# A change to a kernel

A Trainium2 kernel in Tile. Each change is traced through the code before it is run; then its result is given, and at the end why.

## The inputs

From the reference program:

~~~python
D_MODEL = 1024
BATCH = 1
SEQ = 2048
DEPTH = 1
DEC_BATCH = 8
DEC_SEQ = 8
PAST_LEN = 16384
PAGE_SIZE = 128
D_MIX = 2 * D_MODEL
W_POOL = D_MIX // 2
W_LRU = D_MIX - W_POOL
POOL_WINDOWS = (2, 4, 8, 16)
N_POOL_GROUPS = 4
POOL_GROUP = W_POOL // N_POOL_GROUPS
POOL_BUF = 15
LRU_HEADS = 8
LRU_HEAD_DIM = W_LRU // LRU_HEADS
CONV_WIDTH = 4
CONV_BUF = CONV_WIDTH - 1
LRU_C = 8.0
NORM_EPS = 1e-6
D_IN = 2 * W_POOL + 2 * W_LRU
kernel_name = "hymba_pool_rglru_decoder_step"
_drawn_inputs = setup_inputs
def setup_inputs(seed: int = 0) -> dict:
    key = jax.random.key(seed)
    ks = jax.random.split(key, 20)
    f32 = jnp.float32
    a0 = jax.random.uniform(ks[15], (DEPTH, W_LRU), f32, 0.9, 0.999)
    a_base = a0 ** (1.0 / LRU_C)
    return {
        "x_prompt": jax.random.normal(ks[0], (BATCH, SEQ, D_MODEL), f32),
        "x_sample": jax.random.normal(ks[1], (DEC_BATCH, DEC_SEQ, D_MODEL), f32),
        "state_pool": jax.random.normal(ks[2], (DEPTH, DEC_BATCH, POOL_BUF, W_POOL), f32),
        "state_conv": jax.random.normal(ks[3], (DEPTH, DEC_BATCH, CONV_BUF, W_LRU), f32),
        "state_lru": 0.5 * jax.random.normal(ks[4], (DEPTH, DEC_BATCH, W_LRU), f32),
        "norm_pre": 1.0 + 0.1 * jax.random.normal(ks[5], (DEPTH, D_MODEL), f32),
        "norm_post": 1.0 + 0.1 * jax.random.normal(ks[6], (DEPTH, D_MODEL), f32),
        "w_in": jax.random.normal(ks[7], (DEPTH, D_MODEL, D_IN), f32) * D_MODEL ** -0.5,
        "pool_w": jax.random.normal(ks[8], (DEPTH, N_POOL_GROUPS, POOL_GROUP, POOL_GROUP), f32) * POOL_GROUP ** -0.5,
        "pool_scale": 1.0 + 0.1 * jax.random.normal(ks[9], (DEPTH, W_POOL), f32),
        "conv_w": jax.random.normal(ks[10], (DEPTH, CONV_WIDTH, W_LRU), f32) * CONV_WIDTH ** -0.5,
        "conv_b": 0.02 * jax.random.normal(ks[11], (DEPTH, W_LRU), f32),
        "lru_wa": jax.random.normal(ks[12], (DEPTH, LRU_HEADS, LRU_HEAD_DIM, LRU_HEAD_DIM), f32) * LRU_HEAD_DIM ** -0.5,
        "lru_ba": 0.02 * jax.random.normal(ks[13], (DEPTH, W_LRU), f32),
        "lru_wx": jax.random.normal(ks[14], (DEPTH, LRU_HEADS, LRU_HEAD_DIM, LRU_HEAD_DIM), f32) * LRU_HEAD_DIM ** -0.5,
        "lru_bx": 0.02 * jax.random.normal(ks[16], (DEPTH, W_LRU), f32),
        "lru_lam": jnp.log(a_base) - jnp.log1p(-a_base),
        "w_out": jax.random.normal(ks[17], (DEPTH, D_MIX, D_MODEL), f32) * D_MIX ** -0.5,
    }
def setup_inputs(seed=0):
    import zlib
    import numpy as np
    out = dict(_drawn_inputs(seed))
    spreads = {}
    factors = {'lru_ba': 8.0, 'lru_bx': 7.673}
    for name, (base, spread) in spreads.items():
        noise = np.random.default_rng([zlib.crc32(name.encode()), seed]).standard_normal(out[name].shape)
        drawn = base * np.exp(spread * noise) if base else spread * noise
        out[name] = __import__('jax').numpy.asarray(drawn.astype(out[name].dtype))
    for name, factor in factors.items():
        out[name] = (out[name] * factor).astype(out[name].dtype)
    return out
~~~

## The kernel

This version passes the check below. Parts that the changes do not touch are left out, as marked.

~~~python
import math
from contextlib import ExitStack
import numpy as np
import concourse.bass as bass
import concourse.tile as tile
from concourse import mybir
from concourse._compat import with_exitstack
F32 = mybir.dt.float32
F32R = mybir.dt.float32r
I32 = mybir.dt.int32
AF = mybir.ActivationFunctionType
ALU = mybir.AluOpType
P = 128
D = 1024
KT = D // P
T_P = 2048
N_S, S_S = 8, 8
T_ALL = T_P + N_S * S_S
CW = 426
CHUNKS = [(s, min(s + CW, T_ALL)) for s in range(0, T_ALL, CW)]
NCH = len(CHUNKS)
LAST = NCH - 1
XO = 16
XR = [(s - (XO if e == T_ALL else 0), e) for s, e in CHUNKS]
assert all(b - a <= CW for a, b in XR)
PW = T_P - CHUNKS[LAST][0]
PB = 15
CB = 3
# ... lines 29 to 35 stand in the diff
NH = 8
NBLK = 16
EPS = 1e-6
LOG2E = 1.4426950408889634
LN2_HI = 0.693359375
LN2_LO = -2.12194440e-4
ROUND = 12582912.0
PIECE = 512
# ... lines 44 to 51 stand in the diff
MS_AT = 7
@with_exitstack
def hymba_kernel(
# ... lines 55 to 62 left out
    w_out: bass.AP,
# ... lines 64 to 72 left out
):
    nc = tc.nc
    sb = ctx.enter_context(tc.tile_pool(name="sb", bufs=1))
    ps = ctx.enter_context(tc.tile_pool(name="ps", bufs=4, space=bass.MemoryType.PSUM))
    def t_tile(name, dtype=F32):
        return sb.tile([P, TW], dtype, tag="t", bufs=T_BUFS, name=name)
    def e_tile(name):
        return sb.tile([P, EW], F32, tag="e", bufs=E_BUFS, name=name)
    def raw_tile(name):
        return sb.tile([P, 512], F32, tag="raw", bufs=RAW_BUFS, name=name)
    def half_tile(name, dtype=F32R):
        return sb.tile([P, 2, 4 * P], dtype, tag="whl", bufs=8, name=name)
    def z_psum(name):
        return ps.tile([P, 512], F32, tag="z", bufs=4, name=name)
    def s_psum(name):
        return ps.tile([P, 512], F32, tag="s", bufs=4, name=name)
    def split(hi, lo, src, hi_eng, lo_eng):
        if hi_eng is nc.scalar:
            hi_eng.copy(out=hi, in_=src)
        else:
            hi_eng.tensor_copy(out=hi, in_=src)
        lo_eng.tensor_tensor(out=lo, in0=src, in1=hi.bitcast(F32), op=ALU.subtract)
# ... lines 95 to 108 left out
    def softplus4():
        lam = parT[:, C_LAM:C_LAM + NH]
        V = nc.vector
# ... lines 112 to 114 left out
        V.tensor_scalar(out=m, in0=lam, scalar1=-1.0, scalar2=0.0, op0=ALU.mult, op1=ALU.max)
        V.scalar_tensor_tensor(out=z, in0=lam, scalar=-1.0, in1=lam, op0=ALU.mult, op1=ALU.max)
        V.tensor_scalar(out=n, in0=z, scalar1=LOG2E, scalar2=126.0, op0=ALU.mult, op1=ALU.min)
        V.tensor_scalar(out=n, in0=n, scalar1=ROUND, scalar2=-ROUND, op0=ALU.add, op1=ALU.add)
        V.scalar_tensor_tensor(out=r, in0=n, scalar=LN2_HI, in1=z, op0=ALU.mult, op1=ALU.subtract)
        V.scalar_tensor_tensor(out=r, in0=n, scalar=LN2_LO, in1=r, op0=ALU.mult, op1=ALU.add)
        V.tensor_scalar(out=r, in0=r, scalar1=-1.0, scalar2=None, op0=ALU.max)
        V.tensor_scalar(out=q, in0=r, scalar1=1.0 / math.factorial(8), scalar2=None, op0=ALU.mult)
        for i in range(7, 0, -1):
            V.scalar_tensor_tensor(out=q, in0=q, scalar=1.0 / math.factorial(i), in1=r, op0=ALU.add, op1=ALU.mult)
        V.tensor_scalar(out=n, in0=n, scalar1=-1.0, scalar2=127.0, op0=ALU.mult, op1=ALU.add)
        V.tensor_copy(out=n8, in_=n)
        V.tensor_scalar(out=n8, in0=n8, scalar1=23, scalar2=None, op0=ALU.logical_shift_left)
        V.scalar_tensor_tensor(out=e, in0=q, scalar=1.0, in1=n8.bitcast(F32), op0=ALU.add, op1=ALU.mult)
        V.tensor_scalar(out=q, in0=e, scalar1=2.0, scalar2=None, op0=ALU.add)
        V.reciprocal(out=q, in_=q)
        V.tensor_tensor(out=e, in0=e, in1=q, op=ALU.mult)
        V.tensor_tensor(out=r, in0=e, in1=e, op=ALU.mult)
        V.tensor_scalar(out=q, in0=r, scalar1=1.0 / 15, scalar2=None, op0=ALU.mult)
        for i in range(6, 0, -1):
            V.scalar_tensor_tensor(out=q, in0=q, scalar=1.0 / (2 * i + 1), in1=r, op0=ALU.add, op1=ALU.mult)
        V.scalar_tensor_tensor(out=q, in0=q, scalar=1.0, in1=e, op0=ALU.add, op1=ALU.mult)
        V.scalar_tensor_tensor(out=q, in0=q, scalar=2.0, in1=m, op0=ALU.mult, op1=ALU.add)
        V.tensor_scalar(out=lam4, in0=q, scalar1=4.0, scalar2=None, op0=ALU.mult)
    mixed = tc.dram_tile([P, NBLK, T_ALL], F32, name="mixed")
    def load_w(blk):
        t = []
        for h in range(2):
            r = raw_tile(f"wr{blk}_{h}")
            nc.sync.dma_start(out=r, in_=w_in[blk, :, 512 * h:512 * (h + 1)])
            t.append(half_tile(f"w{blk}_{h}"))
            split(t[h][:, 0, :], t[h][:, 1, :], r, nc.scalar, nc.gpsimd)
        return t
    def load_small(src, n, name):
        r = raw_tile(name + "r")
        nc.sync.dma_start(out=r[:, :n], in_=src)
        return split_small(r, n, name)
    def split_small(r, n, name):
# ... lines 153 to 158 stand in the diff
    xraw = [None] * NCH
    def load_x(c, k0, k1):
        lo, hi = XR[c]
        W = hi - lo
        if xraw[c] is None:
            xraw[c] = half_slot(f"xr{c}", F32)
        dst = xraw[c][:, k0 * W:k1 * W].rearrange("p (k t) -> p k t", t=W)
        return nc.sync.dma_start(out=dst, in_=xt[:, k0:k1, lo:hi])
    def x_part(c, k):
        lo, hi = XR[c]
        W = hi - lo
        if xraw[c] is not None:
            return xraw[c][:, k * W:(k + 1) * W]
        t = raw_tile(f"x{c}_{k}")[:, :W]
        nc.sync.dma_start(out=t, in_=xt[:, k, lo:hi])
        return t
    def mean_sq(c, acc):
        ms = s_psum(f"ms{c}")[:, :XR[c][1] - XR[c][0]]
        nc.tensor.matmul(ms, lhsT=ones, rhs=acc, start=True, stop=True)
        return ms
    def rsqrt_table(ms, r, preload=True):
        if preload:
            nc.scalar.preload_act_table_set("natural_log_exp_and_others")
        nc.scalar.activation(out=r, in_=ms, func=AF.Ln, scale=1.0 / D, bias=epsT)
        nc.scalar.activation(out=r, in_=r, func=AF.Exp, scale=-0.5)
    def rsqrt_newton(acc, ms, r):
        V = nc.vector
        V.scalar_tensor_tensor(out=acc, in0=ms, scalar=D * EPS, in1=r, op0=ALU.add, op1=ALU.mult)
        V.scalar_tensor_tensor(out=acc, in0=acc, scalar=-0.5 / D, in1=r, op0=ALU.mult, op1=ALU.mult)
        V.scalar_tensor_tensor(out=r, in0=acc, scalar=1.5, in1=r, op0=ALU.add, op1=ALU.mult)
    def normalise(c, r, lo_engs, squares={}):
        W = XR[c][1] - XR[c][0]
        if xn[c] is None:
            xn[c] = half_slot(f"xh{c}", F32R), half_slot(f"xl{c}", F32R)
        los = []
        def lo():
            if los:
                p, src = los.pop(0)
                lo_part(c, p, src, lo_engs[p.start // W * len(lo_engs) // KT])
        for k in range(KT):
            src = x_part(c, k)
            last = nc.vector.scalar_tensor_tensor(
                out=src, in0=src, scalar=col(C_NP, k), in1=r, op0=ALU.mult, op1=ALU.mult)
            n = 1 if xraw[c] is None or (c == 1 and k < 2) else 2
            if n == 1 or k % 2:
                k0 = k + 1 - n
                if n == 2:
                    src = xraw[c][:, k0 * W:(k + 1) * W]
# ... lines 207 to 215 left out
        eng.tensor_tensor(out=xn[c][1][:, p], in0=src, in1=xn[c][0][:, p].bitcast(F32), op=ALU.subtract)
# ... lines 217 to 221 left out
    def z_k(out, w, c, k, ext=False):
        W = XR[c][1] - XR[c][0]
        o = 0 if ext or c < LAST else XO
        wh, wl = w_k(w, k)
# ... lines 226 to 229 left out
    def z_matmul(w, c, name, ext=False):
        lo, hi = XR[c] if ext else CHUNKS[c]
# ... lines 232 to 237 left out
        for i, (wh, wl, ah, al) in enumerate(terms):
# ... lines 239 to 243 left out
    def hist_tile(name):
        return sb.tile([P, 16], F32, tag="hist", bufs=4, name=name)
    def pool_evac(blk, j, c, Z, hist, rs):
        E = e_tile(f"e{blk}_{c}")
        W = CHUNKS[c][1] - CHUNKS[c][0]
# ... lines 249 to 274 left out
    def pool_window(blk, g, c, E):
        w = WINDOWS[g]
        L = PB + CW if c < LAST else PB + PW + N_S * SP_ST
        src, sh = E, 1
        cur = None
        while sh < w:
            dst = (t_tile if g == 0 and c < LAST else e_tile)(f"s{blk}_{c}_{sh}")
            last = 2 * sh == w
            first = PB if last else 2 * sh - 1
# ... lines 284 to 286 left out
            src, sh = dst, 2 * sh
        S = src
        d = t_tile(f"d{blk}_{c}")
        W = CHUNKS[c][1] - CHUNKS[c][0]
# ... lines 291 to 317 left out
    def pool_mm(g, c, ds, sgs, pw):
        Ys = []
        for j in range(2):
            Y = s_psum(f"y{2 * g + j}_{c}")[:, :CHUNKS[c][1] - CHUNKS[c][0]]
# ... lines 322 to 324 left out
            Ys.append(Y)
        return Ys
    def pool_out(g, c, sgs, Ys):
        lo, hi = CHUNKS[c]
        for j in range(2):
# ... lines 330 to 332 left out
            stores.append(nc.sync.dma_start(out=mixed[:, blk, lo:hi], in_=sgs[j]))
    def load_pw(g):
        return load_small(pool_w[g], 512, f"pw{g}")
    def fold_load(g, q):
        r = raw_tile(f"wt{g}_{q}")
        nc.sync.dma_start(out=r, in_=w_pt[g, q])
        h = sb.tile([P, EW], F32R, tag="e", bufs=E_BUFS, name=f"wth{g}_{q}")[:, :512]
        l = sb.tile([P, 512], F32R, tag="raw", bufs=RAW_BUFS, name=f"wtl{g}_{q}")
        split(h, l, r, nc.scalar, nc.gpsimd)
        return h, l
    def fold_mm(g, q, hr, pw):
        F = s_psum(f"f{g}_{q}")
# ... lines 345 to 347 left out
                (hr[0][:, o[i]:o[i] + P], hr[1][:, o[i]:o[i] + P],
                 pw[:, 0, 256 * i:256 * (i + 1)], pw[:, 1, 256 * i:256 * (i + 1)]) for i in range(2)])
        t = wA[q]
# ... lines 351 to 356 stand in the diff
            nc.sync.dma_start(out=r, in_=w_in[blk, :, 512 * h:512 * (h + 1)])
            split(t[h][:, 0, :], t[h][:, 1, :], r, nc.scalar, nc.gpsimd)
    def pool_direct(g, c, ds, sgs):
        lo, hi = CHUNKS[c]
        for j in range(2):
# ... lines 362 to 364 left out
            stores.append(nc.sync.dma_start(out=mixed[:, blk, lo:hi], in_=sgs[j]))
    def pool_tail(g, c, ds, sgs, pw):
        pool_out(g, c, sgs, pool_mm(g, c, ds, sgs, pw))
    def conv_stage(b, c, U, hist):
        W = CHUNKS[c][1] - CHUNKS[c][0]
        E = e_tile(f"u{b}_{c}")
        n = W if c < LAST else W_LRU_LAST
        if c < LAST:
            nc.scalar.copy(out=E[:, CB:CB + W], in_=U)
        else:
            nc.scalar.copy(out=E[:, CB:CB + PW], in_=U[:, :PW])
            nc.scalar.copy(
# ... lines 377 to 385 left out
        xs = e_tile(f"xs{b}_{c}")[:, :n]
        nc.scalar.activation(
            out=xs, in_=U if c < LAST else E[:, CB:CB + n], func=AF.Identity,
# ... lines 389 to 411 left out
        I = s_psum(f"i{b}_{c}")[:, :n]
# ... lines 413 to 443 left out
    def lru_out(b, c, h, sg):
        lo, hi = CHUNKS[c]
        W = hi - lo
        if c < LAST:
            nc.gpsimd.tensor_tensor(out=sg, in0=sg, in1=h, op=ALU.mult)
        else:
# ... lines 450 to 453 left out
            s3 = sg[:, PW:W].rearrange("p (s t) -> p s t", t=S_S)
            nc.gpsimd.tensor_tensor(out=s3, in0=s3, in1=seq8(h, PW, SC_ST, CB, S_S), op=ALU.mult)
    def lru_store(s):
        b, c = STEPS[s]
        lo, hi = CHUNKS[c]
        nc.sync.dma_start(out=mixed[:, 8 + b, lo:hi], in_=S[s]["sg"])
    V, G, A = nc.vector, nc.gpsimd, nc.scalar
# ... lines 461 to 471 left out
        (eng.copy if eng is A else eng.tensor_copy)(out=wt[b][h][:, 0, :], in_=w_src(b, h))
    def w_lo(b, h, eng):
        eng.tensor_tensor(out=wt[b][h][:, 1, :], in0=w_src(b, h), in1=wt[b][h][:, 0, :].bitcast(F32), op=ALU.subtract)
# ... lines 475 to 477 left out
        V.tensor_scalar(out=xg[k], in0=x_part(0, k), scalar1=col(C_NP, k), scalar2=None, op0=ALU.mult)
    def x_hi(k):
        A.copy(out=xn[0][0][:, k * CW:(k + 1) * CW], in_=xg[k])
    def x_lo(k, eng):
        p = slice(k * CW, (k + 1) * CW)
        eng.tensor_tensor(out=xn[0][1][:, p], in0=xg[k], in1=xn[0][0][:, p].bitcast(F32), op=ALU.subtract)
    sqt = {}
    def square(c, k0, k1):
        A.activation(out=sqt[c][:, k0 * CW:k1 * CW], in_=xraw[c][:, k0 * CW:k1 * CW], func=AF.Square)
    def fold(c, eng, acc, ns):
        W = XR[c][1] - XR[c][0]
# ... lines 489 to 496 left out
    with tc.manual_schedule():
# ... lines 498 to 560 left out
        for eng, o in ((G, 0), (V, half)):
# ... lines 562 to 602 left out
        def sums(c, eng):
            acc = t_tile(f"xa{c}")[:, :XR[c][1] - XR[c][0]]
# ... lines 605 to 619 left out
        SQUARES = {3: (0, 1), 5: (2, 3)}
# ... lines 621 to 626 left out
        LO_ENGS = {2: [V], 3: [V, G, V, G], 4: [V, G]}
        for c in range(1, NCH):
            n = c + 1 if c < LAST else None
            W = CHUNKS[c][1] - CHUNKS[c][0]
# ... lines 631 to 640 left out
            def rsqrt():
                ms = mean_sq(n, accs[n])
# ... lines 643 to 659 left out
            else:
# ... lines 661 to 666 left out
                if c == 2:
                    add_parts()
                    parts = [square_part(k) for k in range(4, KT)]
                    add_parts()
                if n and c not in WIN_LATE:
                    ds.append(pool_window(0, 0, c, E[0]))
                for k in range(KT):
# ... lines 674 to 678 left out
            if n:
                last = normalise(n, r, LO_ENGS[n], SQUARES if c == 1 else {})
            if c == 1:
                silus()
            while len(ds) < 2:
                ds.append(pool_window(len(ds), 0, c, E[len(ds)]))
# ... lines 685 to 689 left out
            Zg.append(gate(1))
# ... lines 691 to 693 left out
            if c == 2:
                normalise(0, r0, [G])
# ... lines 696 to 698 left out
                pool_out(0, c, sgs, Ys)
            pend = (0, c, ds, sgs, pw0)
    for q in range(1, 4):
# ... lines 702 to 710 stand in the diff
                for j in range(2):
                    blk = 2 * g + j
                    Z = z_matmul(wA[2 * j:2 * j + 2] if c == LAST else wA + [j], c, f"v{blk}_{c}", c == LAST)
                    if c == LAST and g + 1 == NG:
                        wv.append(load_w(16 + 8 * j))
                    E, prevE[j] = pool_evac(blk, j, c, Z, prevE[j], None)
                    ds.append(pool_window(blk, g, c, E))
            def gate_blocks():
                for j in range(2):
# ... lines 720 to 723 left out
                    sg = t_tile(f"sg{blk}_{c}")[:, :W]
                    nc.scalar.activation(out=sg, in_=Z, func=AF.Silu)
                    sgs.append(sg)
# ... lines 727 to 744 left out
    late = sb.tile([P, LATE], F32, tag="late", bufs=1, name="late")
# ... lines 746 to 748 left out
    ol = late[:, 472:544].rearrange("p (b t) -> p b t", b=NH)
    with tc.issue_after(stores[-1].ins):
        nc.sync.dma_start(out=stc, in_=st_conv)
# ... lines 752 to 804 stand in the diff
            nc.sync.dma_start(out=r, in_=w_in[blk, :, 512 * h:512 * (h + 1)])
            return r
        def work(r, lo_eng):
            t = half_tile(f"w{blk}_{h}")
            box.setdefault(blk, []).append(t)
            split(t[:, 0, :], t[:, 1, :], r, nc.scalar, lo_eng)
        return load, work
    def gate_w_job(b):
        def load():
            r = raw_tile(f"lw{b}")[:, :256]
            nc.sync.dma_start(out=r, in_=lru_w[b])
            return r
        def work(r, lo_eng):
# ... lines 818 to 829 stand in the diff
        js = [[], [], [], [], []]
        if b == 0:
            js[0].append(gate_w_job(0))
        if b + 1 < NH:
            js[0].append(gate_w_job(b + 1))
            js[1].append(w_job(17 + b, 0, w_box))
            js[2].append(w_job(17 + b, 1, w_box))
# ... lines 837 to 862 stand in the diff
        b, c = STEPS[s]
        t = S[s]
        t["h"], t["nh"] = lru_scan(b, c, *t["rgv"], S[s - 1]["nh"] if c else None)
# ... lines 866 to 868 left out
    def gate_sg(s):
        b, c = STEPS[s]
        W = CHUNKS[c][1] - CHUNKS[c][0]
        sg = t_tile(f"lsg{b}_{c}")[:, :W]
        nc.scalar.activation(out=sg, in_=S[s]["G"], func=AF.Sigmoid)
        S[s]["sg"] = sg
    def gate_sg_mul(s):
        nc.vector.tensor_tensor(out=S[s]["sg"], in0=S[s]["sg"], in1=S[s]["G"], op=ALU.mult)
    def recip(s):
        v = S[s]["rgv"][2]
        nc.vector.reciprocal(out=v, in_=v)
    def gates(s):
        b, c = STEPS[s]
        t = S[s]
        R, I = gate_matmuls(b, c, *t["x"])
        t["rgv"] = lru_gates(b, c, t["xs"], R, I)
    lws = None
    V, G = nc.vector, nc.gpsimd
    def sqrt(s):
        r = S[s]["rgv"][0]
        nc.scalar.activation(out=r, in_=r, func=AF.Sqrt)
    with tc.manual_schedule():
        for s, (b, c) in enumerate(STEPS):
            t = S[s] = {}
            last_b = b == NH - 1
# ... lines 894 to 900 stand in the diff
                lws = sb.tile([P, 2, 512], F32R, tag="sw", bufs=1, name="lws")
            if s % 2 == 0:
                for i in range(max(s - 3, 0), s - 1):
                    sqrt(i)
            if s >= 3:
                tail_scan(s - 3)
# ... lines 907 to 916 stand in the diff
            t["nh_u"], t["xs"] = conv_stage(b, c, U, S[s - 1]["nh_u"] if c else None)
            if s >= 1:
                gates(s - 1)
                recip(s - 1)
            t["x"] = conv_split(b, c, t["xs"])
# ... lines 922 to 1047 stand in the diff
_OUTS = [
    ((T_ALL, D), "float32"),
    ((8, P, N_S + 1, PB), "float32"),
# ... lines 1051 to 1053 left out
def _lay_out(inp):
    f = {k: np.asarray(v) for k, v in inp.items()}
    x = np.concatenate([f["x_prompt"].reshape(T_P, D), f["x_sample"].reshape(N_S * S_S, D)], axis=0)
    xt = x.T.reshape(KT, P, T_ALL).transpose(1, 0, 2)
    w_in = f["w_in"][0].reshape(KT, P, 32, P).transpose(2, 1, 0, 3).reshape(32, P, KT * P)
    w_pt = f["w_in"][0][:, :D].T.reshape(NG, 2, P, 4, 256).transpose(0, 3, 2, 1, 4).reshape(NG, 4, P, 512)
# ... lines 1060 to 1066 left out
    norm_post = np.broadcast_to(f["norm_post"][0], (P, D))
    st_pool = f["state_pool"][0].transpose(2, 0, 1).reshape(8, P, N_S, PB)
    st_conv = f["state_conv"][0].transpose(2, 0, 1).reshape(NH, P, N_S, CB).transpose(1, 0, 2, 3)
    st_lru = f["state_lru"][0].transpose(1, 0).reshape(NH, P, N_S).transpose(1, 0, 2)
    return dict(xt=xt, x=x, w_in=w_in, w_pt=w_pt, pool_w=pool_w, lru_w=lru_w, w_out=f["w_out"][0], par=par,
                norm_post=norm_post, st_pool=st_pool, st_conv=st_conv, st_lru=st_lru)
# ... lines 1073 to 1079 stand in the diff
        arrays[f"in_{name}"] = a
        args.append(nc.dram_tensor(f"in_{name}", a.shape, mybir.dt.from_np(a.dtype), kind="ExternalInput").ap())
    for i, (shape, dtype) in enumerate(_OUTS):
        args.append(nc.dram_tensor(f"out_{i}", shape, mybir.dt.from_np(np.dtype(dtype)), kind="ExternalOutput").ap())
# ... lines 1084 to 1087 left out
    y_p = y[:T_P].reshape(1, T_P, D)
    y_s = y[T_P:].reshape(N_S, S_S, D)
    op = op.transpose(2, 3, 0, 1).reshape(N_S + 1, PB, D)
    oc = oc.reshape(P, NH, N_S + 1, CB).transpose(2, 3, 1, 0).reshape(N_S + 1, CB, D)
    ol = ol.transpose(2, 1, 0).reshape(N_S + 1, D)
# ... lines 1093 to 1095 left out
~~~

## The check

Each version is built for the chip and then run in the instruction-level simulator with its race detector on. The run must end, and the outputs must be finite and agree with the reference within bounds. A version can fail by a data race, a semaphore race, a deadlock, NaN or inf, wrong values, a read of memory that it has not written, or a refusal by the build. The simulator fills memory that was never written with NaN and refuses most reads of bytes that still belong to an earlier tile. Tile gives a tile its slot at its first write; tiles of one tag take their slots in the order in which the code first writes them, while other ready work may be reordered; a deadlock over slots is found when the kernel is built. The race detector takes semaphore waits and drains, with what follows from them, as order. Queue order serves between TensorE's matmuls and transposes, except in the row-tile case below; on another engine it does not order a compute instruction's write after an earlier compute instruction's read, whatever the distance. It also counts as data races, when nothing orders them, two engines on one PSUM bank and 32-partition quadrant, reads included; two matmuls from different row tiles of one tiling mode into one bank and quadrant; and two Pool instructions in which different Q7 cores both read or both write the same 16 partitions, the cores being counted from each operand's start partition. A wait on an engine's compute instruction covers its earlier compute instructions. Most reads of SBUF or PSUM bytes last written under another tensor's name are refused, padding included.

## Change 1, to the kernel above

~~~diff
--- before.py
+++ after.py
@@ -29,7 +29,7 @@
 SP_ST = PB + S_S
 SC_ST = CB + S_S
 W_LRU_LAST = PW + N_S * SC_ST
-TW = max(PB + CW, W_LRU_LAST)
+TW = max(PB + CW, W_LRU_LAST, 512)
 EW = max(PB + CW, PB + PW + N_S * SP_ST, 512)
 NG = 4
 WINDOWS = (2, 4, 8, 16)
@@ -44,8 +44,9 @@
 C_SCALE, C_CW, C_CB, C_BA, C_BX, C_LAM, C_NP = 0, 8, 40, 48, 56, 64, 72
 N_PAR = 80
 WIN_LATE = (3,)
-N_STAGE = 4
-STAGE_FROM = 17
+T3, T1, T2, T4 = range(4)
+PER_SLOT = KT * CW // (2 * PIECE)
+N_PAIR = T_P // (2 * P)
 LATE = 544
 MS0_AT = 9
 MS1_AT = 5
@@ -153,6 +154,10 @@
         t = sb.tile([P, 2, 512], F32R, tag="sw", bufs=1, name=name)
         split(t[:, 0, :n], t[:, 1, :n], r[:, :n], nc.scalar, nc.gpsimd)
         return t
+    wtd = tc.dram_tile([P, 4, KT, PIECE], F32, name="wtd")
+    s2d = tc.dram_tile([P, N_PAIR, 2, PIECE], F32, name="s2d")
+    def tp_tile(name):
+        return sb.tile([P, 512], F32, tag="tp", bufs=4, name=name)
     def half_slot(name, dtype):
         return sb.tile([P, KT * CW], dtype, tag="xn", bufs=2 * NCH, name=name)
     xn = [None] * NCH
@@ -351,6 +356,24 @@
         split(t[:, 0, :], t[:, 1, :], F, nc.scalar, nc.vector)
     def fold_q(g, q, pw):
         fold_mm(g, q, fold_load(g, q), pw)
+    def w_combos():
+        for k in range(KT):
+            r = {}
+            for i, j in ((0, 0), (1, 1), (0, 1), (1, 0)):
+                r[i, j] = tp_tile(f"wo{k}_{i}{j}")
+                nc.sync.dma_start(
+                    out=r[i, j], in_=w_out[(8 * i + k) * P:(8 * i + k + 1) * P, PIECE * j:PIECE * (j + 1)])
+            def sub(j, o, a, b):
+                nc.vector.tensor_tensor(out=o, in0=a, in1=b, op=ALU.subtract)
+                nc.sync.dma_start(out=wtd[:, j, k, :], in_=o)
+            yield
+            sub(T1, r[0, 0], r[0, 1], r[0, 0])
+            yield
+            sub(T3, r[0, 1], r[1, 1], r[0, 1])
+            yield
+            sub(T2, r[1, 1], r[1, 1], r[0, 0])
+            yield
+            sub(T4, r[1, 0], r[1, 0], r[1, 1])
     def load_in(t, blk):
         for h in range(2):
             r = raw_tile(f"wr{blk}_{h}")
@@ -702,9 +725,12 @@
         fold_q(1, q, pw)
     for j in range(2):
         load_in(wB[2 * j:2 * j + 2], 10 + j)
+    combos = w_combos()
     for g in range(1, NG):
         prevE = [None, None]
         for c in range(NCH):
+            for _ in range(3):
+                next(combos, None)
             W = CHUNKS[c][1] - CHUNKS[c][0]
             ds, sgs = [], []
             def values():
@@ -752,53 +778,8 @@
         nc.sync.dma_start(out=stl, in_=st_lru)
     with tc.issue_after(last.ins):
         softplus4()
-    staged = [0]
-    def stage_tile(name):
-        staged[0] += 1
-        if staged[0] > STAGE_FROM and staged[0] % 3 == 0:
-            return half_tile(name, F32)[:, 0, :]
-        return raw_tile(name)
-    pieces = {}
-    per_slot = (KT * CW) // PIECE
-    todo = [(k, h) for k in range(NBLK) for h in range(2)]
-    main, rest = todo[:per_slot * NCH], todo[per_slot * NCH:]
-    rest = [(k, h, q) for (k, h) in rest for q in range(2)]
-    assert len(rest) <= NCH
-    wo = [None] * NCH
-    def piece_job(s, i, k, h, q=None):
-        n = PIECE if q is None else PIECE // 2
-        off = 0 if q is None else q * n
-        def load():
-            r = stage_tile(f"wo{k}_{h}_{off}")[:, :n]
-            nc.sync.dma_start(out=r, in_=w_out[k * P:(k + 1) * P, h * PIECE + off:h * PIECE + off + n])
-            return r
-        def work(r, lo_eng):
-            if wo[s] is None:
-                wo[s] = half_slot(f"wh{s}", F32R), half_slot(f"wl{s}", F32R)
-            ap = [w[:, i * PIECE:i * PIECE + n] for w in wo[s]]
-            split(ap[0], ap[1], r, nc.scalar, lo_eng)
-            pieces.setdefault((k, h), []).append((off, n, ap))
-        return load, work
     TILES = [(s, min(s + P, T_ALL)) for s in range(0, T_ALL, P)]
-    SHORT, SHORT_AT, TAIL = len(TILES) - 1, 8, 256
-    mt = {}
-    def mixed_job(i, q, e):
-        lo, hi = TILES[i]
-        n = hi - lo
-        def load():
-            r = raw_tile(f"mr{i}_{q}_{e}").rearrange("p (b t) -> p b t", t=P)[:, :, :n]
-            b0 = 8 * q + 4 * e
-            nc.sync.dma_start(out=r, in_=mixed[:, b0:b0 + 4, lo:hi])
-            return r
-        def work(r, lo_eng):
-            t = mt[i, 2 * q + e] = half_tile(f"m{i}_{2 * q + e}")
-            hi3 = t[:, 0, :].rearrange("p (b t) -> p b t", t=P)
-            if n < P:
-                lo3 = hi3[:, :, n:2 * n]
-            else:
-                lo3 = t[:, 1, :].rearrange("p (b t) -> p b t", t=P)
-            split(hi3[:, :, :n], lo3, r, nc.scalar, lo_eng)
-        return load, work
+    SHORT = len(TILES) - 1
     def w_job(blk, h, box):
         def load():
             r = raw_tile(f"wr{blk}_{h}")
@@ -818,12 +799,6 @@
             o = 256 * (b % 2)
             split(lws[:, 0, o:o + 256], lws[:, 1, o:o + 256], r, nc.scalar, lo_eng)
         return load, work
-    slot_jobs = []
-    for s in range(NCH):
-        js = [piece_job(s, i, k, h) for i, (k, h) in enumerate(main[s * per_slot:(s + 1) * per_slot])]
-        if s < len(rest):
-            js.append(piece_job(s, per_slot, *rest[s]))
-        slot_jobs.append(js)
     w_box = {16: wu, 24: wgl}
     jobs = {}
     for b in range(NH):
@@ -837,26 +812,292 @@
             js[4] += [w_job(25 + b, h, w_box) for h in range(2)]
         for c in range(NCH):
             jobs[b, c] = js[c]
-    out_jobs = [j for js in slot_jobs for j in js]
-    first_mixed = [mixed_job(0, q, e) for q in range(2) for e in range(2)]
-    queue = out_jobs[0:15] + first_mixed[0:2] + out_jobs[15:19] + first_mixed[2:4] + out_jobs[19:]
-    queue += [mixed_job(1, q, e) for q in range(2) for e in range(2)]
-    inflight = []
-    def issue():
-        while queue and len(inflight) < N_STAGE + (2 if staged[0] >= STAGE_FROM else 0):
-            j = queue.pop(0)
-            inflight.append((j[1], j[0]()))
-    def work(engs):
-        for eng in engs:
-            if inflight:
-                f, r = inflight.pop(0)
-                f(r, eng)
     def run_jobs(js, engs):
         rs = [j[0]() for j in js]
         for i, (j, r) in enumerate(zip(js, rs)):
             j[1](r, engs[i % len(engs)])
-    def load_mixed(i):
-        run_jobs([mixed_job(i, q, e) for q in range(2) for e in range(2)], (nc.vector,))
+    wslots, acc_t = {}, []
+    def region(r, k, i):
+        p = r * KT + k
+        if p // PER_SLOT not in wslots:
+            wslots[p // PER_SLOT] = half_slot(f"ws{p // PER_SLOT}", F32R)
+        o = (p % PER_SLOT * 2 + i) * PIECE
+        return wslots[p // PER_SLOT][:, o:o + PIECE]
+    W_SRC = {"b11": (0, 0), "b21": (1, 0), "b22": (1, 1)}
+    n_wld = [0]
+    def w_load(j, k):
+        n_wld[0] += 1
+        r = stage(f"w{j}_{k}", n_wld[0] % 2)
+        if j in W_SRC:
+            i, h = W_SRC[j]
+            src = w_out[(8 * i + k) * P:(8 * i + k + 1) * P, PIECE * h:PIECE * (h + 1)]
+        else:
+            src = wtd[:, j, k, :]
+        nc.sync.dma_start(out=r, in_=src)
+        return r
+    def w_split(r, k, src, lo_eng=None):
+        split(region(r, k, 0), region(r, k, 1), src, nc.scalar, lo_eng or nc.vector)
+    def load_region(r, j, k0, k1, lo_eng=None):
+        for k in range(k0, k1):
+            w_split(r, k, w_load(j, k), lo_eng)
+    def acc(i):
+        while len(acc_t) <= i:
+            j = len(acc_t)
+            if j < 2 * ACC_SLOT:
+                if j % ACC_SLOT == 0:
+                    acc_slot[0] = half_slot(f"ac{j}", F32)
+                o = j % ACC_SLOT * PIECE
+                acc_t.append(acc_slot[0][:, o:o + PIECE])
+            else:
+                acc_t.append(t_tile(f"ac{j}")[:, :PIECE])
+        return acc_t[i]
+    ACC_SLOT = KT * CW // PIECE
+    acc_slot = [None]
+    def stage(name, e):
+        return (raw_tile, tp_tile)[e](name)
+    def load_a(i, q, e):
+        lo, hi = TILES[i]
+        r = stage(f"a{i}_{q}_{e}", e)
+        b0 = 8 * q + 4 * e
+        nc.sync.dma_start(out=r.rearrange("p (b t) -> p b t", t=P), in_=mixed[:, b0:b0 + 4, lo:hi])
+        return r
+    def split_a(name, src, lo_eng=None):
+        t = half_tile(name)
+        split(t[:, 0, :], t[:, 1, :], src, nc.scalar, lo_eng or nc.vector)
+        return t
+    def tt(out, a, b, op=ALU.subtract, eng=None):
+        (eng or nc.vector).tensor_tensor(out=out, in0=a, in1=b, op=op)
+    def product(bank, a, r, start, stop, c0=0, c1=PIECE):
+        for k in range(KT):
+            ah, al = (a[k // 4][:, i, (k % 4) * P:(k % 4 + 1) * P] for i in range(2))
+            wh, wl = (region(r, k, i)[:, c0:c1] for i in range(2))
+            out = bank[:, c0:c1]
+            nc.tensor.matmul(out, lhsT=ah, rhs=wh, start=start and k == 0, stop=False)
+            nc.tensor.matmul(out, lhsT=ah, rhs=wl, start=False, stop=False)
+            nc.tensor.matmul(out, lhsT=al, rhs=wh, start=False, stop=stop and k == KT - 1)
+    def product_short(bank, a, r):
+        for k in range(KT):
+            ah = a[:, k // 4, (k % 4) * P:(k % 4 + 1) * P]
+            for i in range(2):
+                nc.tensor.matmul(bank, lhsT=ah, rhs=region(r, k, i), start=(k == 0 and i == 0),
+                                 stop=(k == KT - 1 and i == 1))
+    A = {}
+    raws = {}
+    bank = {}
+    n_bank = [0]
+    def new_bank(name):
+        n_bank[0] += 1
+        return (z_psum, s_psum)[n_bank[0] % 2](name)
+    def load_11(g):
+        raws[g] = [load_a(2 * g, 0, e) for e in range(2)]
+    def prep_11(g, lo_eng=None):
+        A["p1", g] = [split_a(f"a11_{g}_{e}", raws[g][e], lo_eng) for e in range(2)]
+    def load_21(g):
+        raws["b", g] = [load_a(2 * g + 1, 0, e) for e in range(2)]
+    def prep_s3(g, lo_eng=None):
+        A["p7", g] = []
+        for e in range(2):
+            tt(raws["b", g][e], raws[g][e], raws["b", g][e])
+            A["p7", g].append(split_a(f"s3_{g}_{e}", raws["b", g][e], lo_eng))
+    def p1(g):
+        bank["a", g] = new_bank(f"p1_{g}")
+        product(bank["a", g], A["p1", g], 0, True, True)
+        nc.scalar.copy(out=acc(g), in_=bank["a", g])
+    def p7(g):
+        b = new_bank(f"p7_{g}")
+        product(b, A["p7", g], 1, True, True)
+        tt(acc(N_PAIR + g), b, acc(g), ALU.add)
+    def short_a(q):
+        lo, hi = TILES[SHORT]
+        n = hi - lo
+        t = half_tile(f"as{q}")
+        for e in range(2):
+            r = stage(f"as{q}_{e}", e).rearrange("p (b t) -> p b t", t=P)[:, :, :n]
+            b0 = 8 * q + 4 * e
+            nc.sync.dma_start(out=r, in_=mixed[:, b0:b0 + 4, lo:hi])
+            h3 = t[:, e, :].rearrange("p (b t) -> p b t", t=P)
+            split(h3[:, :, :n], h3[:, :, n:2 * n], r, nc.scalar, nc.vector)
+        return t
+    rr = {}
+    def load_2(g):
+        for q, i, key in ((0, 2 * g, "x"), (0, 2 * g + 1, "y"), (1, 2 * g + 1, "z")):
+            rr[key, g] = [load_a(i, q, e) for e in range(2)]
+    def prep_s2(g):
+        A["p6", g] = []
+        for e in range(2):
+            x1, y1, z1 = (rr[key, g][e] for key in "xyz")
+            tt(y1, y1, z1, ALU.add)
+            tt(x1, y1, x1)
+            A["p6", g].append(split_a(f"s2_{g}_{e}", x1))
+            nc.sync.dma_start(out=s2d[:, g, e, :], in_=x1)
+    def prep_22(g):
+        A["p4", g] = [split_a(f"a22_{g}_{e}", rr["z", g][e]) for e in range(2)]
+    def prep_s1(g):
+        A["p5", g] = [split_a(f"s1_{g}_{e}", rr["y", g][e]) for e in range(2)]
+    def p6(g):
+        b = new_bank(f"p6_{g}")
+        product(b, A["p6", g], 2, True, True)
+        tt(acc(2 * N_PAIR + g % 2), b, acc(g), ALU.add)
+        tt(acc(N_PAIR + g), b, acc(N_PAIR + g), ALU.add)
+    def p4(g):
+        b = bank["c", g] = new_bank(f"p4_{g}")
+        product(b, A["p4", g], 1, True, True)
+        tt(acc(2 * N_PAIR + 2 + g % 2), b, acc(N_PAIR + g), ALU.add)
+    def stats(i, n=P):
+        return sb.tile([P, 8], F32, tag="st", bufs=3, name=f"st{i}")[:n]
+    def load_res(i):
+        lo, hi = TILES[i]
+        xs = []
+        for h in range(2):
+            xr = e_tile(f"xr{i}_{h}")[:hi - lo, :PIECE]
+            nc.sync.dma_start(out=xr, in_=x[lo:hi, h * PIECE:(h + 1) * PIECE])
+            xs.append(xr)
+        return xs
+    def square(o, junk, st, g):
+        nc.scalar.activation(out=junk, in_=o, func=AF.Square, accum_out=st[:, g:g + 1])
+    def rsqrt_cols(st, n_sq):
+        V = nc.vector
+        ms, r, u = st[:, 5:6], st[:, 6:7], st[:, 7:8]
+        V.tensor_scalar(out=ms, in0=st[:, 0:1], scalar1=1.0 / D, scalar2=EPS, op0=ALU.mult, op1=ALU.add)
+        for g in range(1, n_sq):
+            V.scalar_tensor_tensor(out=ms, in0=st[:, g:g + 1], scalar=1.0 / D, in1=ms, op0=ALU.mult, op1=ALU.add)
+        nc.scalar.activation(out=r, in_=ms, func=AF.Sqrt)
+        V.tensor_scalar(out=u, in0=ms, scalar1=-0.5, scalar2=None, op0=ALU.mult)
+        V.reciprocal(out=r, in_=r)
+        V.tensor_scalar(out=u, in0=u, scalar1=r, scalar2=r, op0=ALU.mult, op1=ALU.mult)
+        V.tensor_scalar(out=r, in0=u, scalar1=1.5, scalar2=r, op0=ALU.add, op1=ALU.mult)
+        return r
+    def finish(i, os, r, xs):
+        lo, hi = TILES[i]
+        n = hi - lo
+        for h in range(2):
+            nc.vector.scalar_tensor_tensor(
+                out=os[h], in0=os[h], scalar=r, in1=gp[:n, h * PIECE:(h + 1) * PIECE], op0=ALU.mult, op1=ALU.mult)
+            tt(xs[h], os[h], xs[h], ALU.add, nc.gpsimd)
+            nc.sync.dma_start(out=y[lo:hi, h * PIECE:(h + 1) * PIECE], in_=xs[h])
+    def p5(g):
+        b = new_bank(f"p5_{g}")
+        product(b, A["p5", g], 0, True, True)
+        i = 2 * g + 1
+        xs = load_res(i)
+        st = stats(i)
+        u2, c21, c22 = (acc(2 * N_PAIR + j + g % 2) for j in (0, 2, 4))
+        u3 = acc(N_PAIR + g)
+        square(c21, bank["c", g], st, 0)
+        tt(c22, b, u3, ALU.add)
+        tt(u3, b, u2, ALU.add)
+        square(c22, b, st, 1)
+        finish(i, [c21, c22], rsqrt_cols(st, 2), xs)
+    def load_4(g):
+        rr["w", g] = [load_a(2 * g, 1, e) for e in range(2)]
+        rr["s", g] = []
+        for e in range(2):
+            r = stage(f"s2r{g}_{e}", e)
+            nc.sync.dma_start(out=r, in_=s2d[:, g, e, :])
+            rr["s", g].append(r)
+    def prep_12(g):
+        A["p2", g] = [split_a(f"a12_{g}_{e}", rr["w", g][e]) for e in range(2)]
+    def prep_s4(g):
+        A["p3", g] = []
+        for e in range(2):
+            s2 = rr["s", g][e]
+            tt(s2, rr["w", g][e], s2)
+            A["p3", g].append(split_a(f"s4_{g}_{e}", s2))
+    R21, R22 = 2, 1
+    def p2(g):
+        b = bank["d", g] = new_bank(f"p2_{g}")
+        product(b, A["p2", g], R21, True, True)
+        tt(acc(g), b, acc(g), ALU.add)
+    def p3(g):
+        b = bank["e", g] = new_bank(f"p3_{g}")
+        product(b, A["p3", g], R22, True, True)
+        i = 2 * g
+        xs = load_res(i)
+        st = stats(i)
+        c11, c12 = acc(g), acc(N_PAIR + g)
+        square(c11, bank["d", g], st, 0)
+        tt(c12, b, c12, ALU.add)
+        square(c12, b, st, 1)
+        finish(i, [c11, c12], rsqrt_cols(st, 2), xs)
+    def p3_last(g):
+        V = nc.vector
+        i = 2 * g
+        lo, hi = TILES[i]
+        H = PIECE // 2
+        xs = load_res(i)
+        st = stats(i)
+        bs = [new_bank(f"p3_{g}_{h}") for h in range(2)]
+        c11, c12 = acc(g), acc(N_PAIR + g)
+        square(c11, bank["d", g], st, 0)
+        ys = [raw_tile(f"y{i}_{h}") for h in range(2)]
+        def gain(h, a, o):
+            tt(ys[h][:, a], o, gp[:, h * PIECE + a.start:h * PIECE + a.stop], ALU.mult)
+        gain(0, slice(0, PIECE), c11)
+        halves = [slice(h * H, (h + 1) * H) for h in range(2)]
+        for h, a in enumerate(halves):
+            product(bs[h], A["p3", g], R22, True, True, a.start, a.stop)
+        for h, a in enumerate(halves):
+            tt(c12[:, a], bs[h][:, a], c12[:, a], ALU.add)
+            square(c12[:, a], bs[h][:, a], st, 1 + h)
+            if h == 0:
+                gain(1, a, c12[:, a])
+        ms = rsqrt_cols
+        r = rsqrt_cols(st, 3)
+        gain(1, halves[1], c12[:, halves[1]])
+        for h in range(2):
+            V.scalar_tensor_tensor(out=ys[h], in0=ys[h], scalar=r, in1=xs[h], op0=ALU.mult, op1=ALU.add)
+            nc.sync.dma_start(out=y[lo:hi, h * PIECE:(h + 1) * PIECE], in_=ys[h])
+    S_ = {}
+    def short_1():
+        S_["fg"] = sb.tile([P, 2, 512], F32, name="fg")
+        b = new_bank("s1")
+        product_short(b, S_["a1"], 0)
+        nc.scalar.copy(out=S_["fg"][:, 0, :], in_=b)
+    def short_2():
+        b = new_bank("s2")
+        product_short(b, S_["a1"], 0)
+        f, g = (S_["fg"][:, i, :] for i in range(2))
+        tt(g, b, f, ALU.add)
+    def short_3(h):
+        b = new_bank(f"s3{h}")
+        product_short(b, S_["a2"], (R21, R22)[h])
+        f = S_["fg"][:, h, :]
+        tt(f, b, f, ALU.add)
+    def short_out():
+        lo, hi = TILES[SHORT]
+        n = hi - lo
+        xs = load_res(SHORT)
+        st = stats(SHORT, n)
+        os = []
+        for h in range(2):
+            f = S_["fg"][:, h, :]
+            dn = stage(f"dn{h}", h)
+            nc.sync.dma_start(out=dn[:n, :], in_=f[n:2 * n, :])
+            tt(f[:n, :], f[:n, :], dn[:n, :], ALU.add)
+            square(f[:n, :], dn[:n, :], st, h)
+            os.append(f[:n, :])
+        finish(SHORT, os, rsqrt_cols(st, 2), xs)
+    early_w = {1: [(0, "b11", k) for k in range(6)],
+               2: [(0, "b11", 6), (0, "b11", 7)] + [(1, T3, k) for k in range(4)],
+               3: [(1, T3, k) for k in range(4, 8)]}
+    held = []
+    def early(c, part):
+        if part == 0:
+            held[:] = [(r, k, w_load(j, k)) for r, j, k in early_w.get(c, ())]
+            if c == 3:
+                load_11(0)
+            elif c == 4:
+                load_11(1)
+                load_21(0)
+        elif part == 1:
+            for i, (r, k, src) in enumerate(held[:3]):
+                w_split(r, k, src, (V, G, V)[i])
+            del held[:3]
+        elif part == 2:
+            for i, (r, k, src) in enumerate(held):
+                w_split(r, k, src, (G, G, V)[i])
+            if c == 4:
+                prep_11(0)
     STEPS = [(b, c) for b in range(NH) for c in range(NCH)]
     S = {}
     def tail_scan(s):
@@ -894,7 +1135,7 @@
             js = jobs[b, c]
             jr = [j[0]() for j in js]
             if last_b:
-                issue()
+                early(c, 0)
             U = z_matmul(w_box[16 + b], c, f"u{b}_{c}")
             if s == 0:
                 pool_tail(*pend)
@@ -907,10 +1148,8 @@
             if s >= 1:
                 gate_sg(s - 1)
                 gate_sg_mul(s - 1)
-            if last_b and c:
-                work((V, V, V))
             if last_b:
-                issue()
+                early(c, 1)
             if s >= 3:
                 tail_out(s - 3)
                 lru_store(s - 3)
@@ -922,126 +1161,104 @@
             t["G"] = z_matmul(w_box[24 + b], c, f"lg{b}_{c}")
             for j, r in zip(js, jr):
                 j[1](r, V)
-            if last_b and c:
-                work((G, G, V))
+            if last_b:
+                early(c, 2)
         n = len(STEPS)
         assert n % 2 == 0
-        issue()
         sqrt(n - 3)
         sqrt(n - 2)
+        p1(0)
+        prep_11(1)
         tail_scan(n - 3)
         gate_sg(n - 1)
         gate_sg_mul(n - 1)
-        work((V, V))
-        issue()
         tail_out(n - 3)
         lru_store(n - 3)
         gates(n - 1)
-        while inflight:
-            work((V, G, V))
-            issue()
+        prep_s3(0)
+        p1(1)
+        load_11(2)
         recip(n - 1)
         tail_scan(n - 2)
         tail_out(n - 2)
         sqrt(n - 1)
+        prep_11(2)
+        load_21(1)
+        p7(0)
         tail_scan(n - 1)
         tail_out(n - 1)
         lru_store(n - 2)
         lru_store(n - 1)
+        prep_s3(1)
     gp = sb.tile([P, D], F32, tag="sw", bufs=1, name="gp")
     nc.sync.dma_start(out=gp, in_=norm_post)
     nc.sync.dma_start(out=o_conv, in_=oc)
     nc.sync.dma_start(out=o_lru, in_=ol)
-    def out_matmuls(m, o, k, c0, c1, n):
-        mh, ml = (m[k // 4][:, i, (k % 4) * P:(k % 4 + 1) * P] for i in range(2))
-        h = c0 // PIECE
-        for (off, w, ap) in pieces[(k, h)]:
-            lo, hi = max(c0, h * PIECE + off), min(c1, h * PIECE + off + w)
-            if lo >= hi:
-                continue
-            out = o[:, lo - h * PIECE:hi - h * PIECE]
-            wh, wl = (t[:, lo - h * PIECE - off:hi - h * PIECE - off] for t in ap)
-            first, last = k == 0 and lo == c0, k == NBLK - 1 and hi == c1
-            nc.tensor.matmul(out, lhsT=mh, rhs=wh, start=first, stop=False)
-            nc.tensor.matmul(out, lhsT=mh, rhs=wl, start=False, stop=last and n < P)
-            if n == P:
-                nc.tensor.matmul(out, lhsT=ml, rhs=wh, start=False, stop=last)
-    def out_tile(i, final):
-        V = nc.vector
-        m = [mt[i, e] for e in range(4)]
-        lo, hi = TILES[i]
-        n = hi - lo
-        xs = []
-        for h in range(2):
-            xr = e_tile(f"xr{i}_{h}")[:n, :PIECE]
-            nc.sync.dma_start(out=xr, in_=x[lo:hi, h * PIECE:(h + 1) * PIECE])
-            xs.append(xr)
-        O = [z_psum(f"o{i}_0"), s_psum(f"o{i}_1")]
-        groups = [(0, PIECE, O[0]), (PIECE, D, O[1])]
-        if final:
-            groups = [(0, PIECE, O[0]), (PIECE, D - TAIL, O[1]), (D - TAIL, D, z_psum(f"o{i}_2"))]
-            for c0, c1, o in groups:
-                for k in range(NBLK):
-                    out_matmuls(m, o, k, c0, c1, n)
+    S_["a1"] = short_a(0)
+    load_region(2, T2, 0, 4)
+    for g in range(2, N_PAIR):
+        p1(g)
+        if g == 2:
+            short_1()
+        if g + 1 < N_PAIR:
+            load_11(g + 1)
+            prep_11(g + 1)
+            load_21(g)
+            prep_s3(g)
         else:
-            for k in range(NBLK):
-                for c0, c1, o in groups:
-                    out_matmuls(m, o, k, c0, c1, n)
-        if n < P:
-            for h, (c0, c1, o) in enumerate(groups):
-                up = raw_tile(f"up{i}_{h}")
-                nc.scalar.copy(out=up[n:2 * n, :], in_=o[n:2 * n, :])
-                dn = raw_tile(f"dn{i}_{h}")
-                nc.sync.dma_start(out=dn[:n, :], in_=up[n:2 * n, :])
-                V.tensor_tensor(out=dn[:n, :], in0=o[:n, :], in1=dn[:n, :], op=ALU.add)
-                groups[h] = c0, c1, dn
-        st = sb.tile([P, 8], F32, tag="st", bufs=3, name=f"st{i}")[:n]
-        ms, r, u = st[:, 3:4], st[:, 4:5], st[:, 5:6]
-        ts = [raw_tile(f"y{i}_{h}")[:n, :] for h in range(2)] if final else None
-        def part(c0, c1):
-            return slice(c0 % PIECE, c0 % PIECE + c1 - c0)
-        def square(g):
-            c0, c1, o = groups[g]
-            junk = e_tile(f"j{i}_{g}")
-            nc.scalar.activation(out=junk[:n, :c1 - c0], in_=o[:n, part(c0, c1)], func=AF.Square,
-                                 accum_out=st[:, g:g + 1])
-        def times_gain(g):
-            c0, c1, o = groups[g]
-            V.tensor_tensor(out=ts[c0 // PIECE][:, part(c0, c1)], in0=o[:n, part(c0, c1)], in1=gp[:n, c0:c1], op=ALU.mult)
-        for g in range(len(groups) - 1):
-            square(g)
-            if final:
-                times_gain(g)
-        if final:
-            V.tensor_tensor(out=ms, in0=st[:, 0:1], in1=st[:, 1:2], op=ALU.add)
-            V.tensor_scalar(out=ms, in0=ms, scalar1=1.0 / D, scalar2=EPS, op0=ALU.mult, op1=ALU.add)
+            load_21(g)
+            prep_s3(g)
+            load_2(0)
+            prep_s2(0)
+        if g == 3:
+            load_region(2, T2, 4, 8)
+        elif g == N_PAIR - 1:
+            load_region(0, T1, 0, 8)
+        p7(g - 1)
+    p7(N_PAIR - 1)
+    load_region(1, T4, 0, 8)
+    order, preps = [], []
+    for g in range(0, N_PAIR, 2):
+        if g in (0, N_PAIR - 2):
+            order += [("p6", g), ("p6", g + 1), ("p4", g), ("p5", g), ("p4", g + 1), ("p5", g + 1)]
+            preps += [("p6", g), ("p4", g), ("p6", g + 1), ("p5", g), ("p4", g + 1), ("p5", g + 1)]
         else:
-            V.tensor_scalar(out=ms, in0=st[:, 0:1], scalar1=1.0 / D, scalar2=EPS, op0=ALU.mult, op1=ALU.add)
-        g = len(groups) - 1
-        square(g)
-        V.scalar_tensor_tensor(out=ms, in0=st[:, g:g + 1], scalar=1.0 / D, in1=ms, op0=ALU.mult, op1=ALU.add)
-        nc.scalar.activation(out=r, in_=ms, func=AF.Sqrt)
-        V.tensor_scalar(out=u, in0=ms, scalar1=-0.5, scalar2=None, op0=ALU.mult)
-        if final:
-            times_gain(g)
-        V.reciprocal(out=r, in_=r)
-        V.tensor_scalar(out=u, in0=u, scalar1=r, scalar2=r, op0=ALU.mult, op1=ALU.mult)
-        V.tensor_scalar(out=r, in0=u, scalar1=1.5, scalar2=r, op0=ALU.add, op1=ALU.mult)
-        for h in range(2):
-            t = ts[h] if final else e_tile(f"y{i}_{h}")[:n, :PIECE]
-            if final:
-                V.scalar_tensor_tensor(out=t, in0=t, scalar=r, in1=xs[h], op0=ALU.mult, op1=ALU.add)
-            else:
-                c0, c1, o = groups[h]
-                V.scalar_tensor_tensor(out=t, in0=o[:n, :], scalar=r, in1=gp[:n, c0:c1], op0=ALU.mult, op1=ALU.mult)
-                V.tensor_tensor(out=t, in0=t, in1=xs[h], op=ALU.add)
-            nc.sync.dma_start(out=y[lo:hi, h * PIECE:(h + 1) * PIECE], in_=t)
-    order = [i for i in range(len(TILES)) if i != SHORT]
-    order.insert(SHORT_AT, SHORT)
-    for n, i in enumerate(order):
-        if 0 < n < len(order) - 1:
-            load_mixed(order[n + 1])
-        out_tile(i, n == len(order) - 1)
+            for h in (g, g + 1):
+                order += [("p6", h), ("p4", h), ("p5", h)]
+                preps += [("p6", h), ("p4", h), ("p5", h)]
+    tail = [("p2", 0), ("p2", 1), ("p3", 0)]
+    for g in range(2, N_PAIR):
+        tail += [("p2", g), ("p3", g - 1)]
+    tail.append(("p3", N_PAIR - 1))
+    order += tail
+    preps += tail
+    prep = {"p6": prep_s2, "p4": prep_22, "p5": prep_s1, "p2": prep_12, "p3": prep_s4}
+    mms = {"p6": p6, "p4": p4, "p5": p5, "p2": p2, "p3": p3}
+    n_prep = 1
+    for i, (n, g) in enumerate(order):
+        while n_prep < len(preps) and n_prep - i < 4:
+            kind, pg = preps[n_prep]
+            if kind == "p6":
+                load_2(pg)
+            elif kind == "p2":
+                load_4(pg)
+            prep[kind](pg)
+            n_prep += 1
+        if (n, g) == ("p3", N_PAIR - 1):
+            p3_last(g)
+        else:
+            mms[n](g)
+        if (n, g) == ("p6", 0):
+            short_2()
+            S_["a2"] = short_a(1)
+        elif (n, g) == ("p6", N_PAIR - 1):
+            load_region(2, "b21", 0, 8)
+        elif (n, g) == ("p4", N_PAIR - 1):
+            load_region(1, "b22", 0, 8)
+        elif (n, g) == ("p3", 0):
+            short_3(0)
+            short_3(1)
+            short_out()
 T_BUFS = 9
 RAW_BUFS = 4
 E_BUFS = 4
@@ -1073,7 +1290,8 @@
 def kernel(**inputs):
     import concourse.bacc as _bacc
     from concourse.bass_utils import run_bass_kernel_spmd as _run
-    nc = _bacc.Bacc("TRN2", target_bir_lowering=False, num_devices=1)
+    nc = _bacc.Bacc("TRN2", target_bir_lowering=False, num_devices=1,
+                      dynamic_dma_scratch_size=1024)
     arrays, args = {}, []
     for name, a in _lay_out(inputs).items():
         a = np.ascontiguousarray(a)
~~~

### Trace

1. The diff, hunk by hunk.
- `TW` gains 512 in its max, so tag "t" tiles widen.
- `N_STAGE` and `STAGE_FROM` go. `T3, T1, T2, T4`, `PER_SLOT` and `N_PAIR` come.
- DRAM tiles `wtd` and `s2d`, and SBUF tag "tp" (4 buffers of 2 KiB).
- `w_combos` forms four weight combinations into `wtd`, pumped three steps per chunk in the pool loop.
- `piece_job`, `mixed_job`, the queue and `load_mixed` go.
- New regions in tag "xn", accumulators in "xn" and "t", preps in "whl", banks in "z" and "s", a tile `fg`, and `early`.
- The last block and the drain call `early`, `p1`, `prep_11`, `prep_s3`, `p7`.
- `out_tile` is replaced by seven products over `order` and `preps`.
- `Bacc` receives `dynamic_dma_scratch_size=1024`.

2. Is the algebra right? T1 is `sub(T1, r[0, 0], r[0, 1], r[0, 0])` = B12-B11. T3 = B22-B12. T2 = B22-T1. The last is `r[1, 0] - r[1, 1]` = B21-T2, the negative of the usual T4, and `p4` adds it: `tt(acc(2 * N_PAIR + 2 + g % 2), b, acc(N_PAIR + g), ALU.add)`. On the left, `prep_s2` makes y = A21+A22 and x = y-A11, `prep_s3` gives A11-A21, and `prep_s4` gives A12-S2. C11 = P1+P2, C12 = P1+P6+P5+P3, C21 = P1+P6+P7+P4, C22 = P1+P6+P7+P5. In `p5`, c22 takes b+u3 before u3 is overwritten with b+u2, so C22 and C12's partial are both right. The signs close.

3. Does `w_combos` finish and keep its slots apart? Four yields for each of 8 values of k need 33 `next` calls. The loop offers 3 groups x 5 chunks x 3 = 45. Each k writes four "tp" tiles into four buffers, and the next k's loads wait for the previous subtracts and stores, none of which needs the newer k. `wtd` is complete before `w_load` reads it, with Tile tracking that dependency.

4. Weight regions: `PER_SLOT` = 3408 // 1024 = 3. Three regions x 8 = 24 values of p, so keys 0..7 and 8 slots. p = 0 takes offset 0, p = 11 takes slot 3 at piece offsets 4 and 5, p = 23 takes slot 7. Piece offset 5 ends at 3072, inside 3408. With the two accumulator slots this makes 10, equal to `bufs=2 * NCH` with NCH = 5. Nothing is left over in "xn", and nothing is short.

5. Which tiles does `acc` use? `ACC_SLOT` = 3408 // 512 = 6, and the test is `if j < 2 * ACC_SLOT`, so indices 0..11 live in "xn". From 12 on the line is `acc_t.append(t_tile(f"ac{j}")[:, :PIECE])`. The highest index comes from `p5`: `acc(2 * N_PAIR + j + g % 2) for j in (0, 2, 4)`, with N_PAIR = 8, giving 16..21. So 12..21 are ten separate tiles of tag "t". `T_BUFS = 9` stands unchanged in the diff's context. Does one of the ten retire before the tenth is first written?

6. First writes, run in code order. `p7(4)` writes acc 12, `p7(5)` 13, `p7(6)` 14, `p7(7)` 15. `order` starts p6 0, p6 1, p4 0, p5 0, p4 1, p5 1. `p6(0)` writes 16, `p6(1)` 17, `p4(0)` 18, `p5(0)` 20, `p4(1)` 19, and `p5(1)` reaches `tt(c22, b, u3, ALU.add)` with c22 = acc 21, the tenth.

7. Later uses of the nine at that moment:
- 12 to 15 are read by `p6(4)`..`p6(7)` and again as c12 in `p3(4)`..`p3(7)`. The last is in `p3_last(7)`.
- 16 and 17 are rewritten by `p6(2)` and `p6(3)`, through the same Python objects in `acc_t`, not new tiles.
- 18 and 19 are rewritten by `p4(2)` and `p4(3)`.
- 20 is rewritten by `p5(2)`.
A tile's slot is released only after all of its accessors. None of the nine can be released before the tenth is placed unless their later accessors run first.

8. Could a reordering get round that? Releasing 16 needs `p6(6)` and `p5(6)`. `p5(6)` writes acc 20, which `p5(4)` and the earlier even pairs write first. That even chain touches 16, 18, 20, while the odd chain touches 17, 19, 21. In principle even pairs might run ahead of odd, but tiles of "whl" are first written in code order. Its eight buffers cannot hold the splits for `p5(1)` and `p4(1)` while all preps up to `p5(6)`, a dozen or more products later, are written. The A tiles of `p5(1)` are released only by its matmuls, which can run without acc 21, so that tag alone does not block.

9. Correction to step 8: the block has to be sought on the PSUM side and in VectorE's other tags. `p5(1)`'s bank is read by `tt(c22, b, u3)` into acc 21, so that bank cannot be released until acc 21 has its slot. Its tag has four buffers (`bufs=4`), so only three more of that tag fit beside it at the same time. Pairs 2 to 6 need far more, and each further bank of odd pair 3 stays too: `p6(3)` writes acc 17, whose earlier reader in `p5(1)` follows the blocked write. `load_res(3)` likewise holds two of the four "e" tiles until `finish(3, ...)`, and `p3`'s later "e" tiles come behind. Banks of `p6(3)`, `p4(3)`, `p5(3)` add to the held one, and `p5(5)`'s group more, so both PSUM tags and "e" fill before pair 6 finishes. Releasing 18 or 20 also needs `p5(6)`, and 12 to 15 need the tail. No order frees a "t" slot.

10. Do other "t" tiles matter? Those of the scan phase end before `p5`, so they only come and go. `short_*` uses `fg`, its own tile. The shortage is 10 against 9 by itself.

11. The rest, briefly. `square(c21, bank["c", g], st, 0)` reads SBUF and writes junk to PSUM in fp32, which ScalarE may do by the Trainium skill's PSUM page. `fg` rows n..2n move by DMA from SBUF, legal. `p3_last` writes two halves to two banks. GpSimd in `finish` sees SBUF only. "whl" holds at most 8 prepared tiles plus `a2`; the ninth waits on a matmul already fed. Space: tp 8192 + fg 4096 + "t" about 9 x 284 = 2556 bytes, 14844 in all, against 15360 if the scratch shrinks from 16 KiB to 1 KiB; this fits if the base fitted.

12. Weighing: arithmetic, regions and operands hold, and the space growth is covered. The one certain fault is tag "t", where acc 21's first write in `p5(1)` asks for a tenth slot while nine tiles stay live through later accesses that depend on it. A cycle over slots is met at scheduling, before any simulation. The forecast is that the build reports a deadlock.

Verdict before the run: it deadlocks (chance of passing: 5 in 100).

### Result

The version deadlocked.

~~~text
DeadlockException: Deadlock detected!
Tile ac21_8854 (needed by I-8856, InstTensorTensor from kernel.py::869) is waiting for a slot of tag 't' of pool 'sb' (bufs=9); all of that tag's slots are held by ac12_8298, ac13_8373, ac14_8494, ac15_8521, ac16_8616, ac17_8677, ac18_8711, ac19_8767, ac20_8768.
Tile xr9_0_9258 (needed by I-9259, InstDMACopy from kernel.py::953) is waiting for a slot of tag 'e' of pool 'sb' (bufs=4); all of that tag's slots are held by xr3_0_8849, xr3_1_8851, xr7_0_9122, xr7_1_9124.
Tile p6_5_9304 (needed by I-9305, InstMatmult from kernel.py::875) is waiting for a slot of tag 'z' of pool 'ps' (bufs=4); all of that tag's slots are held by p4_4_9201, p5_1_8824, p5_3_9097, p6_3_9032.
Tile wb21_2_9508 (needed by I-9509, InstDMACopy from kernel.py::836) is waiting for a slot of tag 'tp' of pool 'sb' (bufs=4); all of that tag's slots are held by a13_0_1_9286, a15_0_1_9369, a15_1_1_9373, wb21_0_9500.
Tile s1_6_1_9437 (needed by I-9438, InstTensorCopy from kernel.py::92) is waiting for a slot of tag 'whl' of pool 'sb' (bufs=8); all of that tag's slots are held by as1_8637, s1_5_0_9227, s1_5_1_9230, s1_6_0_9434, s2_5_0_9158, s2_5_1_9164, s2_7_0_9377, s2_7_1_9383.
Tile wb21_5_9520 (needed by I-9521, InstDMACopy from kernel.py::836) is waiting for a slot of tag 'raw' of pool 'sb' (bufs=4); all of that tag's slots are held by a15_0_0_9367, a15_1_0_9371, wb21_1_9504, wb21_3_9512.
If the tiles on a line above must be live at the same time, raise bufs= for their tag or give some of them another tag.
  line 1302, in kernel: with tile.TileContext(nc, schedule_with_timeline_sim=True) as tc:
~~~

## Trying a fix

Steps 5 and 6 found it: ac21, the tenth accumulator of tag "t", meets `T_BUFS = 9`, and ac12 to ac20 hold every slot. The waits for xr9_0, p6_5, wb21_2, s1_6_1 and wb21_5 follow from it. c22 dies in its own `p5`, so one tile can serve both parities without more SBUF.

~~~diff
--- before.py
+++ after.py
@@ -982,5 +982,6 @@
         xs = load_res(i)
         st = stats(i)
-        u2, c21, c22 = (acc(2 * N_PAIR + j + g % 2) for j in (0, 2, 4))
+        u2, c21 = (acc(2 * N_PAIR + j + g % 2) for j in (0, 2))
+        c22 = acc(2 * N_PAIR + 4)
         u3 = acc(N_PAIR + g)
         square(c21, bank["c", g], st, 0)
~~~

Indices now end at 20, so tag "t" has nine accumulators for nine slots, and its last first write is in `p5(0)`. Tile makes each `p5` wait for the previous `finish` before it overwrites c22; that wait points backwards in the code and closes no cycle. SBUF use is unchanged. The remaining risk is a later fault in the tail, in the "raw", "tp" or "whl" rotation or in values, which the first deadlock hid. Chance of passing: 77 in 100.

The patched version passed the check.

The run bears out the cause: with nine accumulators the build finishes and the check passes, though the patched version was not run on a chip. The patch cures the fault and gives up the overlap of neighbouring pairs on c22. The forecast's "its last first write is in `p5(0)`" is false: `p4(1)` follows it in `order` and first writes accumulator 19. `T_BUFS = 10` is another place, untested, at 2048 bytes more.

## Why change 1 failed

The section on the check gives the rule: a tile takes its slot at its first write, and a deadlock over slots is found at build. A slot returns only after its tile's last accessor, so a tile reused through a list stays live until its last use. Before the change, `out_tile` summed the output of each full tile in PSUM and kept no partial sums in tag "t".

On a chip. The build stops while the instructions are being ordered, so no program exists and nothing reaches a chip.

The trace in hindsight. The trace's forecast was right, by the true cause; steps 5 to 7 decided it.

Step 1 is false in "seven products over `order` and `preps`": those lists hold five kinds, and `p1` and `p7` are called outside them.

The result settles step 8's doubt about even pairs running ahead: they do, and still release none of the nine slots. Whether the space fits rested on the left-out base; the patched version, which uses the same space, passed.

To carry over. Where a change caches tiles in a list and reuses them for the rest of the kernel, list every index the accessor can receive, parity terms included, and compare the count of tiles live at the same time with the tag's `bufs`.
